# A change to a kernel

A Trainium2 kernel in Tile. Each change is traced through the code before it is run; then its result is given, and at the end why.

## The inputs

From the reference program:

~~~python
D_MODEL = 2048
BATCH = 1
SEQ = 256
DEPTH = 1
ATTN_WIDTH = D_MODEL // 2
HEAD_DIM = 64
N_DIFF_HEADS = ATTN_WIDTH // (2 * HEAD_DIM)
SSM_WIDTH = D_MODEL // 2
SSM_GROUP = 16
N_SSM_GROUPS = SSM_WIDTH // SSM_GROUP
SSM_STATE = 64
D_FF = -(-8 * D_MODEL // (3 * 256)) * 256
IN_COLS = 3 * ATTN_WIDTH + SSM_WIDTH + 2 * D_MODEL
Q_BLOCK = 128
EPS = 1e-6
DT_MIN = 1e-3
DT_MAX = 1e-1
NEG_INF = -1e30
kernel_name = "hybrid_diffattn_s5_gated_block"
_first_inputs = setup_inputs
_narrow_inputs = setup_inputs
~~~

The reference program's inputs, by name, type and shape:

~~~text
x: float32 [1, 256, 2048]
w_in: float32 [1, 2048, 8192]
lambda_q1: float32 [1, 64]
lambda_k1: float32 [1, 64]
lambda_q2: float32 [1, 64]
lambda_k2: float32 [1, 64]
subln_w: float32 [1, 128]
ssm_a_re: float32 [1, 64, 64]
ssm_a_im: float32 [1, 64, 64]
ssm_log_dt: float32 [1, 64]
ssm_b_re: float32 [1, 64, 64, 16]
ssm_b_im: float32 [1, 64, 64, 16]
ssm_c_re: float32 [1, 64, 16, 64]
ssm_c_im: float32 [1, 64, 16, 64]
ssm_d: float32 [1, 64, 16]
w_glu: float32 [1, 1024, 1024]
b_glu: float32 [1, 1024]
w_attn_branch: float32 [1, 1024, 2048]
w_ssm_branch: float32 [1, 1024, 2048]
w_out: float32 [1, 2048, 2048]
norm_mix_pre: float32 [1, 2048]
norm_mix_post: float32 [1, 2048]
w_ffn_gate: float32 [1, 2048, 5632]
w_ffn_up: float32 [1, 2048, 5632]
w_ffn_down: float32 [1, 5632, 2048]
norm_ffn_pre: float32 [1, 2048]
norm_ffn_post: float32 [1, 2048]
~~~

## The kernel

This version passes the check below. Parts that the changes do not touch are left out, as marked.

~~~python
import math
from contextlib import ExitStack
import concourse.bass as bass
import concourse.tile as tile
from concourse import mybir
from concourse.masks import make_identity
from concourse._compat import with_exitstack
F32 = mybir.dt.float32
F32R = mybir.dt.float32r
BF16 = mybir.dt.bfloat16
I32 = mybir.dt.int32
AF = mybir.ActivationFunctionType
ALU = mybir.AluOpType
AX = mybir.AxisListType
PSUM = bass.MemoryType.PSUM
P = 128
S = 256
DM = 2048
DFF = 5632
NH = 8
NG = 8
EPS = 1e-6
LAM_INIT = 0.8 - 0.6 * math.exp(0.0)
SIDE = 1.4
class InOrder:
    def __init__(self, tc, engine, pin):
        self.tc, self.engine, self.pin = tc, engine, pin
    def __getattr__(self, name):
        f = getattr(self.engine, name)
        def call(*a, **kw):
            ins = f(*a, **kw)
            return self.tc.keep_in_program_order(ins) if self.pin[0] else ins
        return call
class Block:
    def __init__(self, name, nk, load, lhs, evac, order=None, pre=None, post=None,
                 budget=0.0, alloc=None, mm=None, ensure=None, before=None):
        self.name, self.nk, self.load, self.lhs, self.evac = name, nk, load, lhs, evac
        self.order, self.pre, self.post, self.budget = order, pre, post, budget
        self.alloc, self.mm, self.ensure = alloc, mm, ensure
        self.before = before or {}
        self.sets, self.pairs = None, {}
def bank_order(nk, head=1, tail=2):
    steps = []
    banks = [(t, c) for t in range(2) for c in range(2)]
    if head:
        steps.append([(k, t, c) for t, c in banks for k in range(head)])
    for k in range(head, nk - tail):
        steps.append([(k, t, c) for t, c in banks])
    if tail:
        steps.append([(k, t, c) for t, c in banks for k in range(nk - tail, nk)])
    return steps
def token_order(nk, head=0, tail=0):
    steps = []
    if head:
        for t in range(2):
            for k in range(head):
                steps.append([(k, t, c) for c in range(2)])
    else:
        steps.append([(0, t, c) for t in range(2) for c in range(2)])
        head = 1
    for k in range(head, nk - tail):
        steps.append([(k, t, c) for t in range(2) for c in range(2)])
    for t in range(2):
        if tail:
            for c in range(2):
                steps.append([(k, t, c) for k in range(nk - tail, nk)])
    return steps
@with_exitstack
def hybrid_block_kernel(
    ctx: ExitStack,
    tc: tile.TileContext,
    x, w_in, lambda_q1, lambda_k1, lambda_q2, lambda_k2, subln_w,
    ssm_a_re, ssm_a_im, ssm_log_dt, ssm_b_re, ssm_b_im, ssm_c_re, ssm_c_im, ssm_d,
    w_glu, b_glu, w_attn_branch, w_ssm_branch, w_out, norm_mix_pre, norm_mix_post,
    w_ffn_gate, w_ffn_up, w_ffn_down, norm_ffn_pre, norm_ffn_post, out,
):
    nc = tc.nc
    pin = [True]
    V, A, T = (InOrder(tc, e, pin) for e in (nc.vector, nc.scalar, nc.tensor))
    G = nc.gpsimd
    dram = ctx.enter_context(tc.tile_pool(name="dram", bufs=1, space=bass.MemoryType.DRAM))
    stack_u = dram.tile([NG, 2, 3, 32, 2, S], F32, name="stack_u")
    stack_b = dram.tile([NG, 2, 3, 32, 2, 2, P], F32, name="stack_b")
    x, out = x[0], out[0]
    w_in, w_glu, w_wa, w_ws, w_out = w_in[0], w_glu[0], w_attn_branch[0], w_ssm_branch[0], w_out[0]
    w_g, w_u, w_d = w_ffn_gate[0], w_ffn_up[0], w_ffn_down[0]
    const = ctx.enter_context(tc.tile_pool(name="const", bufs=1))
    tpool = ctx.enter_context(tc.tile_pool(name="tpool", bufs=2))
    b8 = ctx.enter_context(tc.tile_pool(name="b8", bufs=6))
    acc_pool = ctx.enter_context(tc.tile_pool(name="acc", bufs=4, space=PSUM))
    side_pool = ctx.enter_context(tc.tile_pool(name="side", bufs=2, space=PSUM))
    ring = ctx.enter_context(tc.tile_pool(name="ring", bufs=1))
    gap = ctx.enter_context(tc.tile_pool(name="gap", bufs=1))
    phase = ctx.enter_context(ExitStack())
    mixp = phase.enter_context(tc.tile_pool(name="mixp", bufs=1))
    late = {}
    uid = [0]
    def nm(s):
        uid[0] += 1
        return f"{s}_{uid[0]}"
    def side():
        return side_pool.tile([P, 512], F32, tag="side", name=nm("side"))
    def side2():
        return side_pool.tile([P, 2, 512], F32, tag="side2", name=nm("side2"), bufs=1)
    cyc = dict(n=0, t=None)
    def side4():
        cyc["n"] += 1
        if cyc["n"] % 4 == 3:
            cyc["t"] = side2()
        return side() if cyc["n"] % 4 in (1, 2) else cyc["t"][:, 1 if cyc["n"] % 4 == 0 else 0, :]
    def big8(dtype=F32, shape=(P, 2048)):
        return b8.tile(list(shape), dtype, tag="b8", name=nm("b8"))
    def small(shape, tag, dtype=F32, bufs=1, pool=None):
        return (pool or mixp).tile(list(shape), dtype, tag=tag, name=nm(tag), bufs=bufs)
    class Scratch:
        def __init__(self, pieces):
            self.t = pieces
            self.at = [0] * len(pieces)
            self.tags = {}
        def tile(self, shape, dtype=F32, tag=None, name=None, bufs=1):
            n = 1
            for d in shape[1:]:
                n *= d
            key = (tag, n)
            if tag is None or key not in self.tags:
                i = next(i for i, a in enumerate(self.at) if a + n <= self.t[i].shape[1])
                self.tags[key] = (i, self.at[i])
                self.at[i] += n
            i, a = self.tags[key]
            v = self.t[i][:shape[0], a:a + n]
            if len(shape) == 3:
                v = v.rearrange("p (a b) -> p a b", a=shape[1])
            return v
    ga = gap.tile([P, 2, 2, 1024], F32, name="ga")
    flat = []
    state = dict(loaded=0, split=0, cap=None, pair=False)
    sums = ga[:, 0].rearrange("p a b -> p (a b)")
    raws, his, los = {}, {}, {}
    def do_load(i):
        blk, k = flat[i]
        if blk.sets:
            kind, kk = blk.sets[k]
            if kind == "D":
                r = ring.tile([P, 1, 1024], F32, tag="raw", name=nm("raw"), bufs=4)
                blk.load(kk, r)
                raws[i] = r[:, 0, :]
            elif kk not in blk.pairs:
                pair = [ga[:, 1, a, :].unsqueeze(1) for a in range(2)]
                for a, r in enumerate(pair):
                    blk.load(kk + a, r)
                blk.pairs[kk] = [r[:, 0, :] for r in pair]
                state["pair"] = True
            return 1
        if late.get("ffn") and i % 8 in (4, 6) and (blk.name != "down" or k >= 8):
            r = big8(shape=(P, 2, 1024))
            blk.load(k, r)
            raws[i], raws[i + 1] = r[:, 0, :], r[:, 1, :]
            return 2
        r = ring.tile([P, 1, 1024], F32, tag="raw", name=nm("raw"), bufs=4)
        blk.load(k, r)
        raws[i] = r[:, 0, :]
        return 1
    def do_split(i):
        blk, k = flat[i]
        if late and i % 5 >= 3:
            h = late["pool"].tile([P, 1024], F32R, tag="hi", name=nm("hi"), bufs=2)
            l = late["pool"].tile([P, 1024], F32R, tag="lo", name=nm("lo"), bufs=2)
        else:
            h = ring.tile([P, 1024], F32R, tag="hi", name=nm("hi"), bufs=3)
            l = ring.tile([P, 1024], F32R, tag="lo", name=nm("lo"), bufs=3)
        if i == 0:
            first_split(h, l, raws.pop(0))
            his[i], los[i] = h, l
            return
        if blk.ensure:
            blk.ensure(k)
        if blk.sets and blk.sets[k][0] != "D":
            kind, kk = blk.sets[k]
            r1, r2 = blk.pairs[kk]
            raw = dict(R2=r2, B1=r1[:, 0:512], T13=sums[:, 0:1024], T24=sums[:, 1024:2048])[kind]
        else:
            raw = raws.pop(i)
        his[i], los[i] = h, l
        h, l = h[:, 0:raw.shape[1]], l[:, 0:raw.shape[1]]
        A.copy(h, raw)
        V.tensor_tensor(l, raw, h.bitcast(F32), op=ALU.subtract)
        if blk.sets and blk.sets[k][0] == "B1":
            do_sums()
            state["pair"] = False
    def do_sums():
        pair = ga[:, 1].rearrange("p a (c n) -> p a c n", c=2)
        b21, b22 = pair[:, 1, 0], pair[:, 1, 1]
        t1, t3, t2, t4 = (sums[:, 512 * n:512 * n + 512] for n in range(4))
        V.tensor_tensor(sums[:, 0:1024].rearrange("p (a n) -> p a n", a=2), pair[:, :, 1], pair[:, 0], op=ALU.subtract)
        V.tensor_tensor(t2, b22, t1, op=ALU.subtract)
        V.tensor_tensor(t4, b21, t2, op=ALU.subtract)
    def ensure(i):
        ahead = min(i + (4 if late else 2 if i else 1), len(flat) - 1)
        hi_i = ahead if state["cap"] is None else min(ahead, state["cap"])
        last = min(ahead + (8 if late.get("ffn") else 4), len(flat) - 1)
        def loads():
            while state["loaded"] <= last:
                blk, k = flat[state["loaded"]]
                if blk.sets and blk.sets[k][0] == "R2" and state["pair"]:
                    break
                state["loaded"] += do_load(state["loaded"])
        loads()
        while state["split"] <= hi_i:
            do_split(state["split"])
            state["split"] += 1
            loads()
    def cap(blk, n, start=False):
        state["cap"] = None if n is None else blk.base + n
        if start:
            pin[0] = True
    def unpin():
        pin[0] = False
    tasks = []
    def pump(budget):
        was, pin[0] = pin[0], False
        while budget > 0 and tasks:
            try:
                r = next(tasks[0][1])
                if r == "switch":
                    tasks.append(tasks.pop(0))
                else:
                    budget -= r
            except StopIteration:
                tasks.pop(0)
        pin[0] = was
        return budget
    carry = [0.0]
    def drain(name):
        while any(n == name for n, _ in tasks):
            try:
                if next(tasks[0][1]) == "switch":
                    tasks.append(tasks.pop(0))
            except StopIteration:
                tasks.pop(0)
    def run_block(blk, base):
        if blk.pre:
            blk.pre()
        accs = blk.alloc() if blk.alloc else {
            (t, c): acc_pool.tile([P, 512], F32, tag="acc", name=nm("acc"))
            for t in range(2) for c in range(2)}
        seen = {}
        total = {}
        for st in blk.order:
            for m in st:
                key = blk.akey(m) if hasattr(blk, "akey") else (m[1], m[2])
                total[key] = total.get(key, 0) + 1
        queued = []
        for n_st, st in enumerate(blk.order):
            if n_st in blk.before:
                blk.before[n_st]()
            ensure(base + max(m[0] for m in st))
            for m in st:
                k, t, c = m
                key = blk.akey(m) if hasattr(blk, "akey") else (t, c)
                n = seen.get(key, 0)
                seen[key] = n + 1
                first, last = n == 0, n + 1 == total[key]
                h, l = his[base + k], los[base + k]
                if base == 0 and k < 3:
                    queued.append((accs[key], blk.lhs(k, t), h, l, slice(c * 512, c * 512 + 512), first, k))
                elif blk.mm:
                    blk.mm(m, accs, h, l, first, last)
                else:
                    xh, xl = blk.lhs(k, t)
                    ps = accs[key]
                    cs = slice(c * 512, c * 512 + 512)
                    T.matmul(ps, xh, h[:, cs], start=first, stop=False)
                    T.matmul(ps, xh, l[:, cs], start=False, stop=False)
                    T.matmul(ps, xl, h[:, cs], start=False, stop=last)
                if last:
                    blk.evac(key, accs)
            queued.sort(key=lambda q: (q[6], q[4].start))
            for n in range(3):
                for ps, x2, h, l, cs, first, _ in queued:
                    T.matmul(ps, x2[n // 2], (l if n == 1 else h)[:, cs], start=first and n == 0, stop=False)
            if base == 0 and st[0][0] == 1:
                pin[0] = False
            queued.clear()
            carry[0] += blk.budget * len(st) / 4.0
            carry[0] = min(pump(carry[0]), blk.budget) if tasks else 0.0
        for k in range(blk.nk):
            his.pop(base + k, None)
            los.pop(base + k, None)
        if blk.post:
            blk.post()
    def load_std(w, col):
        def f(k, r):
            nc.sync.dma_start(
                r, w[k * P:(k + r.shape[1]) * P, col:col + 1024].rearrange("(a p) c -> p a c", p=P))
        return f
    ident = const.tile([P, P], F32, name="ident")
    make_identity(nc, ident)
    identb = const.tile([P, P], BF16, name="identb")
    maskb = const.tile([P, P], BF16, name="maskb")
    half = const.tile([P, 4], F32, name="half")
    V.memset(half, -0.5)
    def transpose(dst, src, rows=P):
        T.transpose(dst, src, ident[:rows, :rows])
    xT_h = tpool.tile([P, 16, S], F32R, tag="T16", name="xT_h")
    xT_l = tpool.tile([P, 16, S], F32R, tag="T16", name="xT_l")
    xn = [big8(), big8()]
    wrow = const.tile([16, P], F32, name="wrow")
    A.dma_start(wrow, norm_mix_pre[0].rearrange("(a p) -> a p", p=P))
    prow = const.tile([96, P], F32, name="prow")
    r0 = 0
    rows = []
    for ap, n in ((norm_ffn_pre[0].rearrange("(a p) -> a p", p=P), 16),
                  (b_glu[0].rearrange("(a p) -> a p", p=P), 8),
                  (ssm_d[0].rearrange("(a g) h -> a (g h)", g=8), 8),
                  (ssm_a_re[0].rearrange("(a g) p -> a (g p)", g=2), 32),
                  (ssm_a_im[0].rearrange("(a g) p -> a (g p)", g=2), 32)):
        rows.append((ap, r0, n))
        r0 += n
    def load_x(cb):
        for t in range(2):
            nc.sync.dma_start(xn[t][:, cb * 512:cb * 512 + 512],
                              x[t * P:(t + 1) * P, cb * 512:cb * 512 + 512])
    def load_x0(cc):
        for t in range(2):
            nc.sync.dma_start(xn[t][:, cc:cc + 256], x[t * P:(t + 1) * P, cc:cc + 256])
    load_x0(0)
    A.activation(const.tile([P, 1], F32, name="pretab"), half[:, :1], AF.Identity)
    warm = big8(BF16, (P, P))
    V.memset(warm, 0.0)
    def warm_up(n):
        for _ in range(n):
            T.matmul(wps[:, :P], warm, warm, start=True, stop=True)
    wps = side()
    warm_up(20)
    wmix = const.tile([P, 16], F32, name="wmix")
    ps = side()
    transpose(ps[:, :16], wrow, 16)
    V.tensor_copy(wmix, ps[:, :16])
    par = const.tile([P, 96], F32, name="par")
    wffn, bglu, dT, are, aim = (par[:, a:b] for a, b in ((0, 16), (16, 24), (24, 32), (32, 64), (64, 96)))
    ssx = const.tile([P, 2, 4], F32, name="ssx")
    def x_transposes(kk):
        ps = side4()
        for j in range(2):
            for t in range(2):
                k = 2 * kk + j
                transpose(ps[:, j * S + t * P:j * S + t * P + P], xn[t][:, k * P:(k + 1) * P])
        return ps
    def x_hi(k, ps):
        c = k % 2 * S
        A.activation(xT_h[:, k, :], ps[:, c:c + S], AF.Identity, scale=wmix[:, k:k + 1])
    def x_lo(k, ps):
        c = k % 2 * S
        V.scalar_tensor_tensor(xT_l[:, k, :], ps[:, c:c + S], wmix[:, k:k + 1],
                               xT_h[:, k, :].bitcast(F32), op0=ALU.mult, op1=ALU.subtract)
    def x_piece(kk):
        ps = x_transposes(kk)
        for k in (2 * kk, 2 * kk + 1):
            x_hi(k, ps)
            x_lo(k, ps)
    def make_rstd(ss, n, tag, inv):
        ms = const.tile([P, n], F32, name=nm(tag + "m"))
        V.tensor_scalar(ms, ss, inv, EPS, op0=ALU.mult, op1=ALU.add)
        r = const.tile([P, n], F32, name=nm(tag))
        G.tensor_tensor(r, ms, half[:, :n], op=ALU.pow)
        return r
    hold = {}
    def x_norm(i):
        if 0 <= i < 8:
            t, cb = i % 2, i // 2
            tc.keep_in_program_order(A.activation(
                small([P, 512], "prob", bufs=2), xn[t][:, cb * 512:cb * 512 + 512], AF.Square,
                accum_out=ssx[:, t, cb:cb + 1]))
        if i == 7:
            tot = const.tile([P, 2], F32, name="ssxt")
            V.tensor_reduce(tot, ssx, axis=AX.X, op=ALU.add)
            hold["rstd"] = make_rstd(tot, 2, "rstdx", 1.0 / DM)
    def dve_exp(dst, src, n, pool):
        M = 12582912.0 + 127.0
        t = {k: pool.tile([P, n], F32, tag=f"ex{k}", name=nm("ex")) for k in "xkrp"}
        V.tensor_scalar(t["x"], src, -87.0, 89.0, op0=ALU.max, op1=ALU.min)
        V.tensor_scalar(t["k"], t["x"], 1.4426950408889634, M, op0=ALU.mult, op1=ALU.add)
        V.tensor_scalar(t["p"], t["k"], M, None, op0=ALU.subtract)
        V.scalar_tensor_tensor(t["r"], t["p"], -0.693359375, t["x"], op0=ALU.mult, op1=ALU.add)
        V.scalar_tensor_tensor(t["r"], t["p"], 2.12194440e-4, t["r"], op0=ALU.mult, op1=ALU.add)
        V.tensor_scalar(t["p"], t["r"], 1.0 / 5040, None, op0=ALU.mult)
        for c in (1.0 / 720, 1.0 / 120, 1.0 / 24, 1.0 / 6, 0.5, 1.0):
            V.scalar_tensor_tensor(t["p"], t["p"], c, t["r"], op0=ALU.add, op1=ALU.mult)
        V.tensor_scalar(t["k"].bitcast(I32), t["k"].bitcast(I32), 23, None, op0=ALU.logical_shift_left)
        V.scalar_tensor_tensor(dst, t["p"], 1.0, t["k"], op0=ALU.add, op1=ALU.mult)
    def dve_sincos(s_out, c_out, th, n, pool):
        M = 12582912.0
        t = {k: pool.tile([P, n], F32, tag=f"sc{k}", name=nm("sc")) for k in "qnzsca"}
        q, nn, z, s, c, a = (t[k] for k in "qnzsca")
        V.tensor_scalar(q, th, 2.0 / math.pi, M, op0=ALU.mult, op1=ALU.add)
        V.tensor_scalar(nn, q, M, None, op0=ALU.subtract)
        hp = math.pi / 2
        import struct
        def trunc(v, bits):
            f = struct.unpack("<I", struct.pack("<f", v))[0]
            f &= ~((1 << (24 - bits)) - 1)
            return struct.unpack("<f", struct.pack("<I", f))[0]
        p1 = trunc(hp, 11)
        p2 = trunc(hp - p1, 11)
# ... lines 405 to 435 left out
    def prep():
# ... lines 437 to 440 left out
        fl = lambda t_: t_.rearrange("p a b -> p (a b)")
        pp = Scratch([ga.rearrange("p a b c -> p (a b c)"), fl(small([P, 4, S], "sre")), fl(small([P, 4, S], "sim"))])
        braw = [big8(shape=(32, 2048)) for _ in range(2)]
        for ap, r, n in rows:
            G.dma_start(prow[r:r + n, :], ap)
        for t_, ap in zip(braw, (ssm_b_re, ssm_b_im)):
            G.dma_start(t_, ap[0].rearrange("(a g) p h -> a (g p h)", g=2))
        cn = [mixp.tile([P, NG, 64], F32, name=nm("cn")) for _ in range(2)]
        for t_, ap in zip(cn, (ssm_c_re, ssm_c_im)):
            G.dma_start(t_, ap[0].rearrange("(a g) h p -> (g h) a p", g=8))
        ldt = pp.tile([32, 2], F32, name="ldt")
        G.dma_start(ldt, ssm_log_dt[0].rearrange("(a g) -> a g", g=2))
        lamv = pp.tile([P, 4, 64], F32, name="lamv")
        for j, ap in enumerate((lambda_q1, lambda_k1, lambda_q2, lambda_k2)):
            G.dma_start(lamv[:, j, :], ap.broadcast_to([P, 64]))
        subw = const.tile([P, P], F32, name="subw")
# ... lines 457 to 461 left out
        ldx = pp.tile([32, 2, 64], F32, name="ldx")
        V.tensor_copy(ldx, ldt.unsqueeze(2).broadcast_to([32, 2, 64]))
        ps = side()
        transpose(ps[:, :32], ldx.rearrange("a g p -> a (g p)"), 32)
        e_in = pp.tile([P, 34], F32, name="e_in")
        V.tensor_copy(e_in[:, 0:32], ps[:, :32])
        lm = pp.tile([P, 2, 64], F32, name="lm")
        V.tensor_tensor(lm, lamv[:, 0:4:2, :], lamv[:, 1:4:2, :], op=ALU.mult)
        V.tensor_reduce(e_in[:, 32:34], lm, axis=AX.X, op=ALU.add)
        e1 = pp.tile([P, 34], F32, name="e1")
        dve_exp(e1, e_in, 34, pp)
        yield 2.0
        nlam = const.tile([P, 1], F32, name="nlam")
# ... lines 475 to 480 left out
        adt = pp.tile([P, 32], F32, name="adt")
        V.tensor_tensor(adt, are, dt, op=ALU.mult)
        rr = mixp.tile([P, 32], F32, name="rr")
# ... lines 484 to 486 left out
        th = pp.tile([P, 8, 32], F32, name="th")
# ... lines 488 to 491 left out
        sn = pp.tile([P, 8, 32], F32, name="sn")
        cs = pp.tile([P, 8, 32], F32, name="cs")
        fl = lambda t_: t_.rearrange("p a b -> p (a b)")
        yield from dve_sincos(fl(sn), fl(cs), fl(th), 256, pp)
        w = [pp.tile([P, 32], F32, name=nm("cw")) for _ in range(6)]
# ... lines 497 to 521 left out
        bb = [mixp.tile([P, 32, 16], F32, name=nm("bb")) for _ in range(2)]
        bc = lambda c_: c_.unsqueeze(1).broadcast_to([P, 16, 32])
        tmp = [pp.tile([P, 16, 32], F32, name=nm("bt")) for _ in range(2)]
        for o, (c0, c1, op) in enumerate(((cre, cim, ALU.subtract), (cim, cre, ALU.add))):
            V.tensor_tensor(tmp[0], bps[0], bc(c0), op=ALU.mult)
            V.tensor_tensor(tmp[1], bps[1], bc(c1), op=ALU.mult)
# ... lines 528 to 530 left out
        for base, levels in ((0, 4), (4, 3)):
            c_ = mixp.tile([P, 32, 1 << levels], F32, name=nm("tabc"))
            s_ = mixp.tile([P, 32, 1 << levels], F32, name=nm("tabs"))
# ... lines 534 to 539 left out
            t1 = pp.tile([P, 32, 8], F32, tag="tt1", name=nm("tt1"))
            t2 = pp.tile([P, 32, 8], F32, tag="tt2", name=nm("tt2"))
            for l in range(levels):
                n = 1 << l
                pc = cs[:, base + l, :].unsqueeze(2).broadcast_to([P, 32, n])
                ps_ = sn[:, base + l, :].unsqueeze(2).broadcast_to([P, 32, n])
                G.tensor_tensor(t1[:, :, :n], c_[:, :, :n], pc, op=ALU.mult)
                G.tensor_tensor(t2[:, :, :n], s_[:, :, :n], ps_, op=ALU.mult)
# ... lines 548 to 553 left out
        hold.update(bb=bb, tabs=tabs, cn=cn)
        blkB, blkC = [], []
        for i in range(2):
            blkB.append([mixp.tile([P, 4, 32], F32, name=nm("blkB")) for _ in range(2)])
            blkC.append([mixp.tile([P, 4, 32], F32, name=nm("blkC")) for _ in range(2)])
            for t_ in blkB[i] + blkC[i]:
                G.memset(t_, 0.0)
        hold.update(blkC=blkC)
        yield 0.1
        bh, bl = (ga[:, i, :, :].rearrange("p a (c o q) -> p (a c) o q", c=4, o=2) for i in range(2))
        for gg in range(NG // 2):
            ps = side()
# ... lines 566 to 576 left out
            yield 0.7
        for n, t_ in enumerate((bh, bh, bl)):
            for j in range(4):
                nc.sync.dma_start(stack_b[:, j // 2, n, :, j % 2].rearrange("g q o n -> q g o n"), t_[32 * j:32 * j + 32])
                yield 0.2
    def table(hh):
# ... lines 583 to 587 left out
        up = lambda t_: t_[:, :, P:S].rearrange("p j (a b) -> p j a b", b=16)
        lo = lambda t_: t_[:, sl, :].unsqueeze(2).broadcast_to([P, 2, 8, 16])
        hi = lambda t_: t_[:, sl, :].unsqueeze(3).broadcast_to([P, 2, 8, 16])
        G.tensor_tensor(up(tcs), hi(ca), lo(cb), op=ALU.mult)
        G.tensor_tensor(t2, hi(sa), lo(sb), op=ALU.mult)
# ... lines 593 to 597 left out
    def mirror(tcs, tss):
        A.copy(tcs[:, :, 0:P], tcs[:, :, S - 1:P - 1:-1])
        A.mul(tss[:, :, 0:P], tss[:, :, S - 1:P - 1:-1], -1.0)
    def u_parts():
        un = hold["u"]
        uT = big8(shape=(P, 8, S))
        hold["yT"] = uT
        uh, ul = big8(shape=(P, 8, S)), big8(shape=(P, 8, S))
        for kk in range(4):
            ps = side()
            for j in range(2):
                for t in range(2):
                    k = 2 * kk + j
                    transpose(ps[:, j * S + t * P:j * S + t * P + P],
                              un[:, t * 1024 + k * P:t * 1024 + (k + 1) * P])
            ks = slice(2 * kk, 2 * kk + 2)
            fl = lambda t_: t_[:, ks, :].rearrange("p a b -> p (a b)")
            A.copy(fl(uT), ps)
            A.copy(fl(uh).bitcast(F32R), ps)
            V.tensor_tensor(fl(ul), ps, fl(uh), op=ALU.subtract)
            yield 0.6
        for n, t_ in enumerate((uh, ul, uh)):
            for j in range(4):
                nc.sync.dma_start(stack_u[:, j // 2, n, :, j % 2].rearrange("g q n -> q g n"), t_[32 * j:32 * j + 32])
                yield 0.3
    def ssm():
# ... lines 624 to 626 left out
        def finish(g, bC, sre, sim):
            yp = side()
            for o, st in enumerate((sre, sim)):
                for j in range(4):
                    T.matmul(yp[32 * j:32 * j + 32, :S], bC[o][:, j, :], st[:, j, :],
                             start=(o == 0), stop=(o == 1), skip_group_check=True)
            V.scalar_tensor_tensor(uT[:, g, :], uT[:, g, :], dT[:, g:g + 1], yp[:, :S],
                                   op0=ALU.mult, op1=ALU.add)
        def group(g):
            cn, bC = hold["cn"], hold["blkC"][g % 2]
            ps = side()
            for o in range(2):
                cd = small([P, 2, 64], "cdup")
                A.copy(cd, cn[o][:, g, :].unsqueeze(1).broadcast_to([P, 2, 64]))
                transpose(ps[:, o * P:(o + 1) * P], cd.rearrange("p a b -> p (a b)"))
            for o in range(2):
# ... lines 643 to 648 left out
        def fetch(hh):
            g, hf = hh // 2, hh % 2
            got = []
            for st, tag in ((stack_u, "us"), (stack_b, "bs")):
                raw = small([96, 2, S], tag + "f", bufs=1)
                nc.sync.dma_start(raw, st[g, hf].rearrange("s q j n -> (s q) j n" if tag == "us" else "s q j o n -> (s q) j (o n)"))
                t_ = small([96, 2, S], tag, F32R)
                A.copy(t_, raw)
                got.append(t_)
            hold["stack"] = got
        def bu_mm(hf):
            us, bs = hold.pop("stack")
            bu = side2()
            for o in range(2):
                for jj in range(2):
                    T.matmul(bu[:, jj, o * S:(o + 1) * S], bs[:, jj, o * P:(o + 1) * P], us[:, jj, :],
                             start=(o == 0), stop=True, skip_group_check=True)
            return bu
        pend = None
# ... lines 668 to 672 left out
        for hh in range(2 * NG):
# ... lines 674 to 678 left out
            if hh + 1 < 2 * NG:
                nxt = table(hh + 1)
            if hf == 1 and g + 1 < NG:
                yield from group(g + 1)
            tA, tB, tC, tD = (small([P, 2, S], "ss" + n) for n in "ABCD")
# ... lines 684 to 724 left out
        finish(*pend)
        y1h, y1l = big8(F32R, (P, 8, S)), big8(F32R, (P, 8, S))
        hold["y1"] = (y1h, y1l)
        yield 0.4
# ... lines 729 to 731 left out
        tc.keep_in_program_order(A.activation(const.tile([P, 1], F32, name="presig"), half[:, :1], AF.Sigmoid))
# ... lines 733 to 736 left out
    def attn():
        q, k, v = hold["q"], hold["k"], hold["v"]
        yh = big8(F32R, (P, 8, S))
        yl = big8(F32R, (P, 8, S))
        hold["ya"] = (yh, yl)
        live = {}
        def s_qk(h):
            ps = side()
            for i, src in enumerate((q, k)):
                for t in range(2):
                    transpose(ps[:, i * S + t * P:i * S + t * P + P],
                              src[:, t * 1024 + h * P:t * 1024 + (h + 1) * P])
            qk = small([P, 2, S], "qk")
            A.copy(qk.rearrange("p a b -> p (a b)"), ps)
            live["qk", h] = qk
            yield 0.1
        off = (0, 256)
        def s_soft(h):
# ... lines 755 to 757 left out
            for t in range(2):
                n = (t + 1) * P
                for c in range(2):
                    cr = slice(64 * c, 64 * c + 64)
                    T.matmul(sc[t][:, c, :], qk[cr, 0, t * P:(t + 1) * P], qk[cr, 1, 0:n],
                             start=(t == 0), stop=False, skip_group_check=True)
            for t in range(2):
                for c in range(2):
                    T.matmul(sc[t][:, c, t * P:t * P + P], identb, maskb,
                             start=False, stop=(t == 1), skip_group_check=True)
            mx = small([P, 2, 2], "mx", bufs=2)
            for t in range(2):
# ... lines 770 to 784 left out
        def s_a(h):
            p_, sm = live["p", h], live.pop(("sm", h))
            rs = small([P, 2, 2], "rs", bufs=2)
            V.reciprocal(rs, sm)
            V.tensor_tensor(rs[:, :, 1], rs[:, :, 1], hold["nlam"].broadcast_to([P, 2]), op=ALU.mult)
            for t in range(2):
                n = (t + 1) * P
                p0, p1 = (p_[:, off[t] + c * n:off[t] + (c + 1) * n] for c in range(2))
                A.activation(p1, p1, AF.Copy, scale=rs[:, t, 1:2])
                V.scalar_tensor_tensor(p0, p0, rs[:, t, 0:1], p1, op0=ALU.mult, op1=ALU.add)
            yield 0.9
        def s_at(h):
            p_ = live.pop(("p", h))
            ps = side()
            for i, (t, kt) in enumerate(((0, 0), (1, 0), (1, 1))):
                transpose(ps[:, i * P:(i + 1) * P], p_[:, off[t] + kt * P:off[t] + (kt + 1) * P])
            aT = small([P, 384], "aT", bufs=2)
            A.copy(aT, ps[:, :384])
            live["aT", h] = aT
            yield 0.1
        def s_pv(h):
            aT = live.pop(("aT", h))
            ps = side()
            vv = lambda kt: v[:, kt * 1024 + h * P:kt * 1024 + (h + 1) * P]
            T.matmul(ps[:, 0:P], aT[:, 0:P], vv(0), start=True, stop=False, skip_group_check=True)
            T.matmul(ps[:, P:2 * P], aT[:, P:2 * P], vv(0), start=False, stop=False, skip_group_check=True)
            T.matmul(ps[:, P:2 * P], aT[:, 2 * P:3 * P], vv(1), start=False, stop=True, skip_group_check=True)
            ss = small([P, 2], "oss", bufs=2)
            o = small([P, 2, P], "o", bufs=2)
# ... lines 814 to 822 left out
        def s_o(h):
            o, ro = live["o", h]
            for t in range(2):
                V.scalar_tensor_tensor(o[:, t, :], o[:, t, :], ro[:, t:t + 1], hold["subw"],
                                       op0=ALU.mult, op1=ALU.mult)
            yield 0.4
        def s_out(h):
            o, _ = live.pop(("o", h))
            ps = side()
            for t in range(2):
                transpose(ps[:, t * P:(t + 1) * P], o[:, t, :])
            A.copy(yh[:, h, :], ps[:, :S])
            V.tensor_tensor(yl[:, h, :], ps[:, :S], yh[:, h, :].bitcast(F32), op=ALU.subtract)
            yield 0.4
# ... lines 837 to 841 left out
    def lhs_of(th, tl):
        def f(k, t):
            return th[:, k, t * P:(t + 1) * P], tl[:, k, t * P:(t + 1) * P]
        return f
    eng = [0]
    def scaled_copy(dst, src, sc):
        eng[0] += 1
        if eng[0] % 4:
            A.activation(dst, src, AF.Copy, scale=sc)
        else:
            V.tensor_scalar(dst, src, sc, None, op0=ALU.mult)
    def proj_evac(name):
        def f(key, accs):
            t, c = key
            if name not in hold:
                hold[name] = big8()
            scaled_copy(hold[name][:, t * 1024 + c * 512:t * 1024 + c * 512 + 512], accs[key],
                        hold["rstd"][:, t:t + 1])
        return f
    lx = lhs_of(xT_h, xT_l)
    blocks = []
    def add(*a, **kw):
        b = Block(*a, **kw)
        if b.order is None:
            b.order = bank_order(b.nk)
        blocks.append(b)
        return b
    def first_split(h, l, raw):
        ps = x_transposes(0)
        warm_up(8)
        lo, hi = slice(0, 512), slice(512, 1024)
        V.tensor_copy(h[:, lo], raw[:, lo])
        x_hi(0, ps)
        A.copy(h[:, hi], raw[:, hi])
        for cs in (lo, hi):
            V.tensor_tensor(l[:, cs], raw[:, cs], h[:, cs].bitcast(F32), op=ALU.subtract)
        x_lo(0, ps)
        x_hi(1, ps)
        x_lo(1, ps)
    xdone = [1]
    def x_ensure(k):
        while xdone[0] <= min(k // 2, 7):
            x_piece(xdone[0])
            xdone[0] += 1
        x_norm(k - 8)
    def first_load(k, r):
        if k == 0:
            for c in (0, 512):
                nc.sync.dma_start(r[:, 0, c:c + 512], w_in[0:P, 3072 + c:3584 + c])
            load_x0(256)
            return
        load_std(w_in, 3072)(k, r)
        if k in (1, 3, 6):
            load_x((1, 3, 6).index(k) + 1)
    tasks.append(("prep", prep()))
    add("ssm", 16, first_load, lx, proj_evac("u"), budget=1.2, ensure=x_ensure)
    def post_u():
        tasks.insert(0, ("u", u_parts()))
        tasks.append(("s5", ssm()))
# ... lines 901 to 904 left out
    def post_v():
        tasks.append(("attn", attn()))
        hold["switch"] = True
    blocks[-1].post = post_v
    def ga_evac(half_):
        def f(key, accs):
            t, c = key
            scaled_copy(ga[:, t, half_, c * 512:c * 512 + 512], accs[key], hold["rstd"][:, t:t + 1])
        return f
    for hf in range(2):
        add(f"ga{hf}", 16, load_std(w_in, 4096 + 1024 * hf), lx, ga_evac(hf), budget=SIDE)
    def wa_pre():
        drain("attn")
        for t in range(2):
            for hf in range(2):
                A.activation(ga[:, t, hf, :], ga[:, t, hf, :], AF.Sigmoid)
    def lya(k, t):
        yh, yl = hold["ya"]
        return yh[:, k, t * P:(t + 1) * P], yl[:, k, t * P:(t + 1) * P]
    def wa_evac(hf):
        def f(key, accs):
            t, c = key
            d = ga[:, t, hf, c * 512:c * 512 + 512]
            V.tensor_tensor(d, accs[key], d, op=ALU.mult)
        return f
# ... lines 930 to 932 left out
    def gs_evac(half_):
        def f(key, accs):
            t, c = key
            if ("gs", half_) not in hold:
                hold[("gs", half_)] = big8()
            scaled_copy(hold[("gs", half_)][:, t * 1024 + c * 512:t * 1024 + c * 512 + 512], accs[key],
                        hold["rstd"][:, t:t + 1])
        return f
    for hf in range(2):
        add(f"gs{hf}", 16, load_std(w_in, 6144 + 1024 * hf), lx, gs_evac(hf), budget=SIDE)
    def gs_sigmoid(hf):
        for c in (0, 1024):
            g = hold[("gs", hf)][:, c:c + 1024]
            A.activation(g, g, AF.Sigmoid)
    def glu_pre():
        drain("s5")
        phase.close()
        late["pool"] = phase.enter_context(tc.tile_pool(name="late", bufs=1))
        hold["hT"] = late["pool"].tile([P, 44, S], F32, name="hT")
        hold["y2"] = (big8(F32R, (P, 8, S)), big8(F32R, (P, 8, S)))
    def glu_alloc():
        return [acc_pool.tile([P, 512], F32, tag="acc", name=nm("acc")) for _ in range(4)]
    def glu_mm(m, accs, h, l, first, last):
        k, mt, _ = m
        y1h, y1l = hold["y1"]
        ps = accs[mt // 2][:, (mt % 2) * S:(mt % 2) * S + S]
        ws = slice(mt * P, (mt + 1) * P)
        T.matmul(ps, h[:, ws], y1h[:, k, :], start=(first and mt % 2 == 0), stop=False, skip_group_check=True)
        T.matmul(ps, h[:, ws], y1l[:, k, :], start=False, stop=False, skip_group_check=True)
        T.matmul(ps, l[:, ws], y1h[:, k, :], start=False, stop=last, skip_group_check=True)
    def glu_evac(key, accs):
        mt = key[0]
        if mt % 2 == 0:
            return
        ks = slice(mt - 1, mt + 1)
        sg = hold["hT"][:, ks, :]
        for m in (0, 1):
            A.activation(sg[:, m, :], accs[mt // 2][:, m * S:m * S + S], AF.Sigmoid,
# ... lines 971 to 975 left out
    add("glu", 8, load_std(w_glu, 0), None, glu_evac, mm=glu_mm, alloc=glu_alloc, pre=glu_pre,
        order=[[(k, mt, 0) for mt in range(8)] for k in range(6)]
        + [[(k, mt, 0) for mt in (2 * b, 2 * b + 1) for k in (6, 7)] for b in range(4)], budget=0.6,
        before={2: lambda: gs_sigmoid(0), 4: lambda: gs_sigmoid(1), 6: lambda: cap(glu, 10, True)})
    glu = blocks[-1]
    def ly2(k, t):
        yh, yl = hold["y2"]
        return yh[:, k, t * P:(t + 1) * P], yl[:, k, t * P:(t + 1) * P]
    def ws_evac(hf):
        def f(key, accs):
            t, c = key
            g = hold[("gs", hf)][:, t * 1024 + c * 512:t * 1024 + c * 512 + 512]
            d = ga[:, t, hf, c * 512:c * 512 + 512]
            V.tensor_tensor(g, accs[key], g, op=ALU.mult)
            V.tensor_tensor(d, d, g, op=ALU.add)
        return f
    mT = {}
    def m_transpose(hf):
        if not mT:
            mT["h"] = tpool.tile([P, 16, S], F32R, tag="T16", name="mT_h")
            mT["l"] = tpool.tile([P, 16, S], F32R, tag="T16", name="mT_l")
        for kk in range(4):
            ps = side4()
            for j in range(2):
                for t in range(2):
                    cc = (2 * kk + j) * P
                    transpose(ps[:, j * S + t * P:j * S + t * P + P], ga[:, t, hf, cc:cc + P])
            k0 = hf * 8 + 2 * kk
            A.copy(mT["h"][:, k0:k0 + 2, :].rearrange("p a b -> p (a b)"), ps)
            V.tensor_tensor(mT["l"][:, k0:k0 + 2, :].rearrange("p a b -> p (a b)"), ps,
# ... lines 1006 to 1008 left out
    def ws_post(hf):
        def f():
            tasks.append((f"mt{hf}", m_transpose(hf)))
        return f
# ... lines 1013 to 1015 left out
    def lm(k, t):
        return mT["h"][:, k, t * P:(t + 1) * P], mT["l"][:, k, t * P:(t + 1) * P]
    ssm_ = const.tile([P, 2, 4], F32, name="ssm_")
    ssh = const.tile([P, 2, 4], F32, name="ssh")
    hx = []
    wpost = []
    def wo_pre():
        drain("mt0")
        drain("mt1")
        w_ = big8()
        A.dma_start(w_, norm_mix_post.broadcast_to([P, DM]))
        wpost.append(w_)
        for t in range(2):
            h_ = big8()
            A.dma_start(h_, x[t * P:(t + 1) * P, :])
            hx.append(h_)
        hold["mix"] = [big8(), big8()]
        hold["sc"] = big8()
    def wo_square(key, accs, hf):
        t, c = key
        A.activation(hold["sc"][:, 1536:2048], accs[key], AF.Square, accum_out=ssm_[:, t, 2 * hf + c:2 * hf + c + 1])
    def wo_scale(key, accs, hf):
        t, c = key
        cs = slice(hf * 1024 + c * 512, hf * 1024 + c * 512 + 512)
        V.tensor_tensor(hold["mix"][t][:, cs], accs[key], wpost[0][:, cs], op=ALU.mult)
    def wo_evac(hf):
        def f(key, accs):
            if hf == 1 and key == (1, 1):
                def rest():
                    wo_scale((1, 0), accs, 1)
                    wo_square(key, accs, 1)
                    norm_h(1)
# ... lines 1048 to 1051 left out
            wo_square(key, accs, hf)
            if hf == 1 and key[1] == 1:
                norm_h(0)
            if (hf, key) != (1, (1, 0)):
                wo_scale(key, accs, hf)
            if hf == 1 and key[1] == 1:
                h_add(0, 0)
        return f
# ... lines 1060 to 1062 left out
    def norm_h(t):
        tot = const.tile([P, 1], F32, name=nm("mtot"))
        V.tensor_reduce(tot, ssm_[:, t, :], axis=AX.X, op=ALU.add)
        rm[t] = make_rstd(tot, 1, "rstdm", 1.0 / DM)
        if not zT:
            zT["h"] = tpool.tile([P, 16, S], F32R, tag="T16", name="zT_h")
            zT["l"] = tpool.tile([P, 16, S], F32R, tag="T16", name="zT_l")
    def h_add(t, cb):
        cs = slice(cb * 512, cb * 512 + 512)
        V.scalar_tensor_tensor(hx[t][:, cs], hold["mix"][t][:, cs], rm[t], hx[t][:, cs],
                               op0=ALU.mult, op1=ALU.add)
    def zf(t):
        return ga[:, t].rearrange("p a (k n) -> p (a k) n", n=P)
    def sums_of(k, i, n, part):
        if k == 10:
            return hold["cd"][part][:, (6, 7, 14, 15)[i]:(6, 7, 14, 15)[i] + n]
        return hold["cs"][part][:, i:i + n, k // 8]
    def combos(cb):
        if cb == 0:
            cs = big8(F32R, (P, 2, 4, 2, P))
            hold["cs"], hold["cd"] = (cs[:, 0], cs[:, 1]), [big8(F32R, (P, 16, P)) for _ in range(2)]
        z0, z1 = zf(0), zf(1)
        n = 2 if cb else 4
# ... lines 1086 to 1100 left out
    def h_transpose(t, cb):
        ps = side4()
        for j in range(4):
            k = 4 * cb + j
            transpose(ps[:, j * P:(j + 1) * P], hx[t][:, k * P:(k + 1) * P])
        z = zf(t)[:, 4 * cb:4 * cb + 4, :]
        V.tensor_tensor(z, ps.rearrange("p (a b) -> p a b", a=4),
                        wffn[:, 4 * cb:4 * cb + 4].unsqueeze(2).broadcast_to([P, 4, P]), op=ALU.mult)
        zs[t, cb] = z
    def h_split(t, cb, between=None):
        z = zs[t, cb]
        hi, lo = (zT[n][:, 4 * cb:4 * cb + 4, t * P:(t + 1) * P] for n in "hl")
        def split(a, b):
            A.copy(hi[:, a:b, :], z[:, a:b, :])
            V.tensor_tensor(lo[:, a:b, :], z[:, a:b, :], hi[:, a:b, :].bitcast(F32), op=ALU.subtract)
# ... lines 1116 to 1122 left out
    def h_piece(t, cb):
        h_transpose(t, cb)
        h_split(t, cb)
    def h_square(t, cb):
        tc.keep_in_program_order(A.activation(
            hold["sc"][:, 1536:2048], hx[t][:, cb * 512:cb * 512 + 512], AF.Square,
            accum_out=ssh[:, t, cb:cb + 1]))
    def norm2():
        tot = const.tile([P, 2], F32, name="ssht")
        V.tensor_reduce(tot, ssh, axis=AX.X, op=ALU.add)
        hold["rstd2"] = make_rstd(tot, 2, "rstdh", 1.0 / DM)
        late["ffn"] = True
    add("wo0", 16, load_std(w_out, 0), lm, wo_evac(0), budget=0.6, pre=wo_pre)
    add("wo1", 16, load_std(w_out, 1024), lm, wo_evac(1), budget=0.6,
        order=token_order(16, tail=3)[:-2] + [[(13, 1, 0), (13, 1, 1)], [(14, 1, 0), (15, 1, 0)],
                                              [(14, 1, 1), (15, 1, 1)]],
        before={12: lambda: cap(wo1, 17, True), 13: lambda: cap(wo1, 17, True), 16: lambda: cap(wo1, 18), 17: lambda: h_transpose(0, 0)})
    wo1 = blocks[-1]
    def lz(k, t):
        return zT["h"][:, k, t * P:(t + 1) * P], zT["l"][:, k, t * P:(t + 1) * P]
    def load_ffn(b):
        def f(k, r):
            for w, c0 in ((w_g, 0), (w_u, 512)):
                nc.sync.dma_start(r[:, :, c0:c0 + 512],
                                  w[k * P:(k + r.shape[1]) * P, b * 512:(b + 1) * 512].rearrange("(a p) c -> p a c", p=P))
        return f
    hid = {}
    wpost2 = []
    def ffn_evac(b):
        def f(key, accs):
            t, c = key
            if c == 0:
                return
            sg = hold["sc"][:, t * 512:t * 512 + 512]
            A.activation(sg, accs[(t, 0)], AF.Silu, scale=hold["rstd2"][:, t:t + 1])
            V.scalar_tensor_tensor(sg, accs[(t, 1)], hold["rstd2"][:, t:t + 1], sg,
                                   op0=ALU.mult, op1=ALU.mult)
            hid[(b, t)] = sg
            if t == 1:
                tasks.append((f"hid{b}", hid_t(b)))
        return f
    def hid_t(b):
        for t in range(2):
            ps = side()
            sg = hid.pop((b, t))
            for j in range(4):
                transpose(ps[:, j * P:(j + 1) * P], sg[:, j * P:(j + 1) * P])
            A.copy(hold["hT"][:, 4 * b:4 * b + 4, t * P:(t + 1) * P], ps.rearrange("p (j q) -> p j q", j=4))
            yield 0.5
    NB = DFF // 512
    add("ffn0", 16, load_ffn(0), lz, ffn_evac(0), budget=0.6)
    blocks[-1].order = token_order(16, head=4)[:8] + bank_order(16)[4:]
    ffn0 = blocks[-1]
    quad = lambda k: [(kind, k) for kind in ("R2", "B1", "T13", "T24")]
    plain = lambda *ks: [("D", k) for k in ks]
    SETS = (plain(0, 1, 2, 3) + quad(6) + plain(4, 5) + quad(10) + plain(8, 9) + quad(14)
            + plain(12, 13))
    USES = dict(D=(("P4", 0), ("P5", 1), ("P2", 0), ("P3", 1)), R2=(("P2", 0), ("P3", 1)), B1=(("P1", 0),),
                T13=(("P7", 1), ("P5", 0)), T24=(("P6", 0), ("P4", 1)))
    def s_mm(m, accs, h, l, first, last):
# ... lines 1183 to 1193 left out
        ps, sl = accs[key], slice(c * 512, c * 512 + 512)
        T.matmul(ps, xh, h[:, sl], start=first, stop=False)
        T.matmul(ps, xh, l[:, sl], start=False, stop=False)
        T.matmul(ps, xl, h[:, sl], start=False, stop=last)
    def s_alloc(b):
        def f():
            wide = side2()
            acc = lambda: acc_pool.tile([P, 512], F32, tag="acc", name=nm("acc"))
# ... lines 1202 to 1212 left out
    def s_evac(b):
# ... lines 1214 to 1216 left out
            def gated(t, g, u):
                A.activation(g, g, AF.Silu, scale=hold["rstd2"][:, t:t + 1])
                V.scalar_tensor_tensor(g, u, hold["rstd2"][:, t:t + 1], g, op0=ALU.mult, op1=ALU.mult)
                hid[(b, t)] = g
# ... lines 1221 to 1237 left out
        return f
    every = [[(n, key, c) for key, c in USES[kind]] for n, (kind, _) in enumerate(SETS)]
    s_order = [st[:3] for st in every[:3]] + [[st[3] for st in every[:3]]] + every[3:-2]
    s_order.append([st[i] for i in range(4) for st in every[-2:]])
    for b in range(1, NB):
        add(f"ffn{b}", len(SETS), load_ffn(b), None, s_evac(b), budget=0.6, mm=s_mm, alloc=s_alloc(b), order=s_order)
        blocks[-1].sets = SETS
        blocks[-1].akey = lambda m: m[1]
    def steps(*fs):
        def f():
            for g, *a in fs:
                g(*a)
        return f
    ffn0.before = {
        0: steps((cap, wo1, 19)), 3: steps((h_piece, 1, 0)),
        4: steps((cap, wo1, 20), (h_add, 0, 1)),
        5: steps((cap, wo1, 21), (h_add, 1, 1), (h_piece, 0, 1)),
        6: steps((cap, wo1, 22), (h_add, 0, 2)),
        7: steps((cap, wo1, 23), (h_piece, 1, 1), (h_add, 1, 2)),
# ... lines 1257 to 1265 left out
    def down_ensure(ci):
        if ci % 2:
            return
        k = ci // 2
        hh = small([P, S], "hTh", F32R, bufs=3, pool=late["pool"])
        hl = small([P, S], "hTl", F32R, bufs=3, pool=late["pool"])
        A.copy(hh, hold["hT"][:, k, :])
        V.tensor_tensor(hl, hold["hT"][:, k, :], hh.bitcast(F32), op=ALU.subtract)
        hs[k] = (hh, hl)
    def ldn(ci, t):
        hh, hl = hs[ci // 2]
        return hh[:, t * P:(t + 1) * P], hl[:, t * P:(t + 1) * P]
    def load_dn(ci, r):
        k, c0, n = ci // 2, ci % 2 * 1024, r.shape[1]
        nc.sync.dma_start(r.rearrange("p a c -> p (a c)"), w_d[k * P:(k + 1) * P, c0:c0 + 1024 * n])
    def dn_alloc():
        d = {}
        wide = side2()
        for t in range(2):
            for c in range(4):
                if c < 2:
                    d[(t, c)] = acc_pool.tile([P, 512], F32, tag="acc", name=nm("acc"))
                else:
                    d[(t, c)] = side() if t == 1 else wide[:, c - 2, :]
        return d
    ssf = const.tile([P, 2, 4], F32, name="ssf")
    def dn_evac(key, accs):
        t, c = key
        if key == (0, 0):
            hold["f"] = [tpool.tile([P, DM], F32, tag="T16", name=nm("f")) for _ in range(2)]
            pin[0] = True
        if key == (0, 2):
            return
# ... lines 1299 to 1301 left out
        if c == 3:
            tot = const.tile([P, 1], F32, name=nm("ftot"))
# ... lines 1304 to 1317 left out
    def dn_finish(t, c0, n, eng=None):
        f, r, cs = hold["f"][t], hold["rf", t], slice(c0, c0 + n)
        if eng:
            A.activation(f[:, cs], f[:, cs], AF.Copy, scale=r)
            eng.tensor_tensor(hx[t][:, cs], f[:, cs], hx[t][:, cs], op=ALU.add)
        else:
            V.scalar_tensor_tensor(hx[t][:, cs], f[:, cs], r, hx[t][:, cs], op0=ALU.mult, op1=ALU.add)
        nc.sync.dma_start(out[t * P:(t + 1) * P, cs], hx[t][:, cs])
# ... lines 1326 to 1333 left out
    def dn_pre():
        for b in range(NB):
            drain(f"hid{b}")
    def dn_weights():
        w_ = big8()
        A.dma_start(w_, norm_ffn_post.broadcast_to([P, DM]))
        wpost2.append(w_)
# ... lines 1341 to 1349 left out
_INS = ['x', 'w_in', 'lambda_q1', 'lambda_k1', 'lambda_q2', 'lambda_k2', 'subln_w',
# ... lines 1351 to 1353 left out
_OUTS = [((1, 256, 2048), 'float32')]
def kernel(**inputs):
# ... lines 1356 to 1359 left out
    from concourse.bass_utils import run_bass_kernel_spmd as _run
    nc = _bacc.Bacc("TRN2", target_bir_lowering=False, num_devices=1)
    arrays, args = {}, []
    for name in _INS:
        a = _np.ascontiguousarray(inputs[name])
        arrays[f"in_{name}_dram"] = a
        args.append(nc.dram_tensor(f"in_{name}_dram", a.shape, _mybir.dt.from_np(a.dtype), kind="ExternalInput").ap())
    for i, (shape, dtype) in enumerate(_OUTS):
        dt = _mybir.dt.from_np(_np.dtype(dtype))
        args.append(nc.dram_tensor(f"out_{i}_dram", shape, dt, kind="ExternalOutput").ap())
    with _tile.TileContext(nc, schedule_with_timeline_sim=True) as tc:
        hybrid_block_kernel(tc, *args)
    r = _run(nc, [arrays], core_ids=[0])
# ... lines 1373 to 1375 left out
~~~

## The check

Each version is built for the chip and then run in the instruction-level simulator with its race detector on. The run must end, and the outputs must be finite and agree with the reference within bounds. A version can fail by a data race, a semaphore race, a deadlock, NaN or inf, wrong values, a read of memory that it has not written, or a refusal by the build. The simulator fills memory that was never written with NaN and refuses most reads of bytes that still belong to an earlier tile. Tile gives a tile its slot at its first write; tiles of one tag take their slots in the order in which the code first writes them, while other ready work may be reordered; a deadlock over slots is found when the kernel is built.

## Change 1, to the kernel above

~~~diff
--- before.py
+++ after.py
@@ -145,11 +145,11 @@
                 blk.load(kk, r)
                 raws[i] = r[:, 0, :]
             elif kk not in blk.pairs:
-                pair = [ga[:, 1, a, :].unsqueeze(1) for a in range(2)]
-                for a, r in enumerate(pair):
-                    blk.load(kk + a, r)
-                blk.pairs[kk] = [r[:, 0, :] for r in pair]
-                state["pair"] = True
+                both = big8(shape=(P, 2, 1024)) if kk == 10 else ga[:, 1]
+                for a in range(2):
+                    blk.load(kk + a, both[:, a, :].unsqueeze(1))
+                blk.pairs[kk] = (both[:, 0, :], both[:, 1, :], both)
+                state["pair"] = state["pair"] or kk != 10
             return 1
         if late.get("ffn") and i % 8 in (4, 6) and (blk.name != "down" or k >= 8):
             r = big8(shape=(P, 2, 1024))
@@ -176,7 +176,7 @@
             blk.ensure(k)
         if blk.sets and blk.sets[k][0] != "D":
             kind, kk = blk.sets[k]
-            r1, r2 = blk.pairs[kk]
+            r1, r2, both = blk.pairs[kk]
             raw = dict(R2=r2, B1=r1[:, 0:512], T13=sums[:, 0:1024], T24=sums[:, 1024:2048])[kind]
         else:
             raw = raws.pop(i)
@@ -185,10 +185,10 @@
         A.copy(h, raw)
         V.tensor_tensor(l, raw, h.bitcast(F32), op=ALU.subtract)
         if blk.sets and blk.sets[k][0] == "B1":
-            do_sums()
-            state["pair"] = False
-    def do_sums():
-        pair = ga[:, 1].rearrange("p a (c n) -> p a c n", c=2)
+            do_sums(both)
+            state["pair"] = state["pair"] and kk == 10
+    def do_sums(both):
+        pair = both.rearrange("p a (c n) -> p a c n", c=2)
         b21, b22 = pair[:, 1, 0], pair[:, 1, 1]
         t1, t3, t2, t4 = (sums[:, 512 * n:512 * n + 512] for n in range(4))
         V.tensor_tensor(sums[:, 0:1024].rearrange("p (a n) -> p a n", a=2), pair[:, :, 1], pair[:, 0], op=ALU.subtract)
@@ -201,7 +201,7 @@
         def loads():
             while state["loaded"] <= last:
                 blk, k = flat[state["loaded"]]
-                if blk.sets and blk.sets[k][0] == "R2" and state["pair"]:
+                if blk.sets and blk.sets[k][0] == "R2" and state["pair"] and blk.sets[k][1] != 10:
                     break
                 state["loaded"] += do_load(state["loaded"])
         loads()
~~~

### Trace

1. The diff by hunk.
- `do_load`: for `kk == 10` the pair is loaded into `big8(shape=(P, 2, 1024))`, pool `b8`, tag "b8", 6 slots of 8192 bytes. Pairs 6 and 14 stay in `ga[:, 1]`. `blk.pairs[kk]` becomes a triple. `state["pair"]` is raised only when `kk != 10`.
- `do_split`: unpacks `r1, r2, both`, passes `both` to `do_sums`, and clears the flag only after B1 of pairs 6 and 14.
- `do_sums(both)`: rearranges `both` instead of `ga[:, 1]`. The outputs stay in `sums`, which is `ga[:, 0]`.
- `loads()`: the stop at an R2 entry no longer applies to pair 10.

2. Shapes and names. `both[:, a, :].unsqueeze(1)` is [128, 1, 1024], the shape that `load_ffn` writes with `r[:, :, c0:c0 + 512]` for `c0` 0 and 512. Both halves of both `a` are written, so all 8192 bytes per partition are filled before a read. `both.rearrange("p a (c n) -> p a c n", c=2)` has 512 as `n`, legal for tile and slice alike. For B1 the `if` branch has bound `both`. The VectorE operands are fp32 in SBUF from partition 0. Nothing fails here.

3. Flag and load order. `SETS` has 22 entries: D 0-3, pair 6 at 4-7, D at 8-9, pair 10 at 10-13, D at 14-15, pair 14 at 16-19, D at 20-21. With `late` and "ffn" set, `ahead = i + 4` and `last = ahead + 8`, so loads reach `i + 12`. Could pair 14 overwrite pair 6 in `ga[:, 1]` too early? Its load (entry 16) is reached at `i = 4`. B1 of pair 6 is entry 5, split at `i = 1`, and this clears the flag. Pair 10 neither sets nor clears it. On the far side, B1 of pair 14 is entry 17, split at `i = 13`; R2 of the next block's pair 6 is entry 26, reached at `i = 14`. The flag is clear by then, and Tile orders the DMA write after the earlier reads of `ga`. This closes.

4. `sums` between sets. `do_sums` for pair 10 runs when entry 11 is split, after entries 6 and 7 have been copied and subtracted in program order. Entries 12 and 13 read the new sums. Tile tracks these accesses on `ga`. This closes.

5. Does tag "b8" have a slot for the new tile? Count the holders from `wo_pre`: `w_` (wpost), two `h_` (`hx`), two in `hold["mix"]`, and `hold["sc"]`. That is 6 of 6. `combos(0)` then asks for `cs` and two `cd` tiles, 3 more, which can take the slots of wpost and the two mix tiles once `wo_scale` and `h_add` are done. From then on the holders are `hx[0]`, `hx[1]`, `sc`, `cs`, `cd[0]`, `cd[1]`: again 6 of 6.

6. When do those end? `dn_finish` reads and writes `hx[t]`, so both live to the kernel's end. `sums_of` returns `hold["cd"][part]` for `k == 10` and `hold["cs"][part]` for the other pairs. These are the token-side sums that match the weight sums of the quad entries. `s_mm` is partly left out, but the blocks `ffn1` to `ffn10` all run it over the same `SETS`, and the printed lines create `cs` and `cd` once, under `if cb == 0`. Their last reads therefore fall in `ffn10`. Five slots are held through all blocks that load pair 10.

7. Is the sixth slot, `sc`, free? `ffn_evac` writes `sg = hold["sc"][:, t * 512:t * 512 + 512]` and `hid_t(0)` transposes it. `s_evac` is partly left out, so where its `g` lives is not printed. It must be SBUF, because `hid[(b, t)] = g` is transposed by TensorE, and it needs at least two [128, 512] fp32 pieces, 4096 bytes. Space elsewhere, in bytes: T16 32768, b8 49152, raw 16384, ring hi/lo 24576, `ga` 16384, `hT` 45056, late hi/lo 16384, hTh/hTl 6144. The sum is 206848 of about 212,800, leaving about 6,000. The constants take over 3000 of that: `ident` 512, `identb` 256, `maskb` 256, `wrow` 512, `prow` 512, `par` 384, `subw` 512, `wmix` 64 and the small ones. No separate 4096-byte scratch fits. T16 holds `zT`, and both halves of `ga` hold the pair and the sums. The evacuation scratch is thus in `b8`, most naturally `hold["sc"]`.

8. Case one: `sc` stays in use. The load of pair 10 in `ffn1` is the first write of a seventh tile under a tag with six slots. It waits for a release of `cs` or `cd`, which comes after their last matmuls in `ffn10`. Those depend on the `ffn1` evacuation, whose sums need entries 10-13, the very data the load must bring. The wait closes on itself. Every later ring load stands behind that DMA on `nc.sync` as well.

9. Case two, as a test of the other reading: `s_evac` takes a fresh `big8` per block, and the old `sc` is dead after `hid_t(0)`. Pair 10 of block b+1 is entry 32 counted from block b, loaded at `i = 20`, before the closing evacuations of block b. Scratch tiles first written after it would wait for that pair's release, and the release needs B1 of pair 10 to be split during block b+1. That split needs hi/lo slots freed by matmuls of b+1, whose accumulators wait for block b's evacuation. This also tends to a cycle. Only a scratch first written before the load of entry 32 would escape it.

10. Does the existing use of `big8` in `do_load` contradict the count? It is guarded by `blk.name != "down" or k >= 8`. The `down` loads from 8 on may wait for `cs` and `cd` to end in `ffn10`, since `ffn10`'s own loads are ahead of them in the queue. The blocks with `sets` return before reaching it. The guard fits a full tag during the `ffn` blocks, and the new request for pair 10 has no such protection.

11. Weighing. Shapes, flag order and values hold. Slots do not: `hx` twice, `cs`, `cd` twice and the scratch fill the six b8 slots while pair 10 asks for another in each of ten blocks. The hidden part of `s_evac` leaves a small doubt over the sixth slot. The forecast is a slot deadlock over tag "b8", found while the kernel is built.

Verdict before the run: it deadlocks (chance of passing: 9 in 100).

### Result

The version deadlocked.

~~~text
DeadlockException: Deadlock detected!
Tile b8_1214_6383 (needed by I-6384, InstDMACopy from kernel.py::1146) is waiting for a slot of tag 'b8' of pool 'b8' (bufs=6); all of that tag's slots are held by b8_1042_5353, b8_1043_5355, b8_1046_5359, b8_1187_6181, b8_1188_6182, b8_1189_6183.
Tile hTh_1876_10018 (needed by I-10020, InstTensorCopy from kernel.py::31) is waiting for a slot of tag 'hTh' of pool 'late' (bufs=3); all of that tag's slots are held by hTh_1845_9884, hTh_1852_9912, hTh_1868_9978.
Tile raw_1251_6597 (needed by I-6598, InstDMACopy from kernel.py::1146) is waiting for a slot of tag 'raw' of pool 'ring' (bufs=4); all of that tag's slots are held by raw_1231_6471, raw_1234_6496, raw_1245_6559, raw_1248_6578.
If the tiles on a line above must be live at the same time, raise bufs= for their tag or give some of them another tag.
  line 1370, in kernel: with _tile.TileContext(nc, schedule_with_timeline_sim=True) as tc:
~~~

## Trying a fix

Steps 5 to 8 found this: b8_1214 is the seventh tile. By creation order b8_1042 and b8_1043 are `hx`, b8_1046 is `sc`, and b8_1187 to b8_1189 are `cs` and both `cd`. raw_1251 and hTh_1876 wait downstream of it.

~~~diff
--- before.py
+++ after.py
@@ -146,8 +146,11 @@
                 raws[i] = r[:, 0, :]
             elif kk not in blk.pairs:
-                both = big8(shape=(P, 2, 1024)) if kk == 10 else ga[:, 1]
-                for a in range(2):
-                    blk.load(kk + a, both[:, a, :].unsqueeze(1))
-                blk.pairs[kk] = (both[:, 0, :], both[:, 1, :], both)
+                if kk == 10:
+                    pair = [ring.tile([P, 1, 1024], F32, tag="raw", name=nm("raw"), bufs=4) for _ in range(2)]
+                else:
+                    pair = [ga[:, 1, a, :].unsqueeze(1) for a in range(2)]
+                for a, r in enumerate(pair):
+                    blk.load(kk + a, r)
+                blk.pairs[kk] = [r[:, 0, :] for r in pair]
                 state["pair"] = state["pair"] or kk != 10
             return 1
@@ -177,5 +180,5 @@
         if blk.sets and blk.sets[k][0] != "D":
             kind, kk = blk.sets[k]
-            r1, r2, both = blk.pairs[kk]
+            r1, r2 = blk.pairs[kk]
             raw = dict(R2=r2, B1=r1[:, 0:512], T13=sums[:, 0:1024], T24=sums[:, 1024:2048])[kind]
         else:
@@ -186,11 +189,12 @@
         V.tensor_tensor(l, raw, h.bitcast(F32), op=ALU.subtract)
         if blk.sets and blk.sets[k][0] == "B1":
-            do_sums(both)
+            do_sums(r1, r2)
             state["pair"] = state["pair"] and kk == 10
-    def do_sums(both):
-        pair = both.rearrange("p a (c n) -> p a c n", c=2)
-        b21, b22 = pair[:, 1, 0], pair[:, 1, 1]
+    def do_sums(r1, r2):
+        b11, b12 = r1[:, 0:512], r1[:, 512:1024]
+        b21, b22 = r2[:, 0:512], r2[:, 512:1024]
         t1, t3, t2, t4 = (sums[:, 512 * n:512 * n + 512] for n in range(4))
-        V.tensor_tensor(sums[:, 0:1024].rearrange("p (a n) -> p a n", a=2), pair[:, :, 1], pair[:, 0], op=ALU.subtract)
+        V.tensor_tensor(t1, b12, b11, op=ALU.subtract)
+        V.tensor_tensor(t3, b22, b12, op=ALU.subtract)
         V.tensor_tensor(t2, b22, t1, op=ALU.subtract)
         V.tensor_tensor(t4, b21, t2, op=ALU.subtract)
~~~

Pair 10 leaves `b8` and stays outside `ga`. It takes two of four "raw" slots; entries 10 and 11 finish reading them, and entries 12 and 13 need none. Each ring load waits only for earlier splits, so that wait should not close on itself. SBUF space does not grow. Two subtractions form the same `t1` and `t3` from separate tiles. The risk is another wait at the full ring or in unprinted code; it looks small. Chance of passing: 88 in 100.

The patched version passed the check.

The pass confirms that without the `big8` request for pair 10 the build finds no deadlock; it was not run on a chip. The naming of the six holders by creation order is inference. The patch cures the fault and keeps pair 10 outside `ga`, but takes two of four "raw" slots, so fewer plain loads can be in flight.

## Why change 1 failed

The rule comes from the message: a tag cannot have more tiles live at once than its `bufs`, and a load that needs one more can never start when every release comes after work that needs its data. In the passing kernel pair 10 was loaded into `ga[:, 1]`, a fixed place that asks for no slot, with `state["pair"]` holding back the next pair's load until the sums were formed.

On a chip. The build stops while the instructions are being ordered, so no program exists and nothing reaches a chip.

The trace in hindsight. The forecast was right, by the real cause. Steps 5, 6 and 8 decided it, and they hold except for the last sentence of step 8. That sentence says that every later ring load stands behind the waiting DMA on `nc.sync`. In the message raw_1231, raw_1234, raw_1245 and raw_1248 were created after b8_1214 and already hold slots, so their first writes were placed while the load of b8_1214 still waited. The deadlock over tag "b8" does not need that sentence.

One number in step 9 is false: the last step of `s_order` merges entries 20 and 21, so `ensure` goes from `i = 19`, whose loads reach entry 31, to `i = 21`, and entry 32 is loaded there, not at `i = 20`. That is still before the closing evacuations, so the step's argument is unchanged.

Steps 6, 7 and 9 leaned on the left-out `s_mm` and `s_evac`. Step 7 placed the scratch by eliminating other space, without weighing idle slices of `hT`. The list of holders in the message very likely includes `sc`, which supports case one; case two of step 9 was not needed. The patched version passed with pair 10 in two "raw" tiles, which `b8` does not have to supply.

To carry over. When a staging buffer moves from a fixed tile into a shared tag, list that tag's live tiles at the new first write and the last use of each; if `bufs` is already filled by tiles whose last uses can all run only after the new load, for instance because they depend on its data, the build deadlocks.
